# A change to a kernel

A Trainium2 kernel in Tile. Each change is traced through the code before it is run; then its result is given, and at the end why.

## The inputs

From the reference program:

~~~python
D_MODEL = 2048
BATCH = 1
SEQ = 128
DEPTH = 1
DEC_BATCH = 1
DEC_SEQ = 512
PAST_LEN = 256
GRID_W = 64
N_HEADS_A = 8
HEAD_K = 128
HEAD_V = 128
WIDTH_A = N_HEADS_A * HEAD_V
N_GROUPS_B = 8
GROUP_C = 128
WIDTH_B = N_GROUPS_B * GROUP_C
MIX_WIDTH = WIDTH_A + WIDTH_B
SGU_CHUNK = 128
DELTA_CHUNK = 64
SHORT_CONV = 5
FFN_CONV = 3
D_FF = 5632
N_MOD = 6
EPS = 1e-6
QK_WIDTH = N_HEADS_A * HEAD_K
QKV_WIDTH = 2 * QK_WIDTH + WIDTH_A
IN_OFFSETS = (QKV_WIDTH, QKV_WIDTH + WIDTH_A, QKV_WIDTH + WIDTH_A + 2 * N_HEADS_A,
              QKV_WIDTH + WIDTH_A + 4 * N_HEADS_A, QKV_WIDTH + WIDTH_A + 4 * N_HEADS_A + WIDTH_B)
P_IN = QKV_WIDTH + WIDTH_A + 4 * N_HEADS_A + 2 * WIDTH_B
kernel_name = "hybrid_gdn_gmlp_flow_step"
_first_inputs = setup_inputs
_narrow_inputs = setup_inputs
~~~

The reference program's inputs, by name, type and shape:

~~~text
x_prompt: float32 [1, 128, 2048]
x_sample: float32 [1, 512, 2048]
state_fwd: float32 [1, 1, 8, 128, 128]
state_bwd: float32 [1, 1, 8, 128, 128]
c: float32 [1, 2048]
c_ctx: float32 [2048]
w_ada: float32 [1, 2048, 12288]
b_ada: float32 [1, 12288]
norm1_w: float32 [1, 2048]
w_in: float32 [1, 2048, 6176]
conv_a_w: float32 [1, 1, 5, 3072]
a_log: float32 [1, 2, 8]
dt_bias: float32 [1, 2, 8]
gdn_norm_w: float32 [1, 128]
sgu_norm_w: float32 [1, 1024]
sgu_w: float32 [1, 8, 128, 128]
sgu_b: float32 [1, 8, 128]
w_out: float32 [1, 2048, 2048]
norm2_w: float32 [1, 2048]
w_up: float32 [1, 2048, 11264]
ffn_conv_w: float32 [1, 3, 3, 11264]
ffn_conv_b: float32 [1, 11264]
w_down: float32 [1, 5632, 2048]
final_norm_w: float32 [2048]
~~~

## The kernel

This version passes the check below. Parts that the changes do not touch are left out, as marked.

~~~python
from contextlib import ExitStack
import concourse.bass as bass
import concourse.tile as tile
from concourse import mybir
from concourse._compat import with_exitstack
F32 = mybir.dt.float32
F32R = mybir.dt.float32r
AF = mybir.ActivationFunctionType
ALU = mybir.AluOpType
PSUM = bass.MemoryType.PSUM
DRAM = bass.MemoryType.DRAM
D = 2048
KD = 16
TL, TC = 512, 128
T = TL + TC
HALF = 320
H = 8
NF = 44
EPS = 1e-6
CTX_OFF = 516
CONV_LEN = 644
ROWS, GW = 8, 64
NPAR = 5
SVAT = (1, 3, 5)
LOG = False
PACK = (("ident", 128), ("b_ada", 6 * KD), ("n1w", KD), ("n2w", KD), ("fnw", KD), ("dmask", 256), ("a_log", 16),
        ("dt_bias", 16), ("i16", 16), ("rmask", 2), ("lv", 32), ("nl32", 32), ("i32", 32), ("conv_a", 120),
        ("gdn_w", 1), ("sgu_nw", 8))
class Light:
    def __init__(self, gen, deps=(), lat=0.0):
        self.gen, self.deps, self.lat = gen, deps, lat
        self.ready, self.done = None, None
class Weave:
    def __init__(self):
        self.t = 0.0
        self.lights = []
        self.busy, self.used = {}, {}
    def charge(self, e, cost):
        self.busy[e] = max(self.busy.get(e, 0.0), self.t) + cost
        self.used[e] = cost
    def add(self, gen, deps=(), lat=0.0):
        x = Light(gen, deps, lat)
        self.lights.append(x)
        return x
    def _ready(self, x):
        if x.ready is None:
            if any(d.done is None for d in x.deps):
                return None
            x.ready = max([self.t if not x.deps else 0.0] + [d.done for d in x.deps]) + x.lat
        return x.ready
    def _advance(self, x):
        try:
            self.used = {}
            pe, lat = next(x.gen)
            self.t += pe
            x.ready = self.t
            for e, cost in self.used.items():
                if pe:
                    self.busy[e] = max(self.busy[e], self.t + 0.2 + cost)
                x.ready = max(x.ready, self.busy[e])
            x.ready += lat
        except StopIteration:
            x.done = self.t
            self.lights.remove(x)
    def poll(self):
        again = True
        while again:
            again = False
            for x in self.lights:
                r = self._ready(x)
                if r is not None and r <= self.t:
                    self._advance(x)
                    again = True
                    break
    def heavy(self, cost):
        self.t += cost
        self.poll()
    def finish(self, *xs):
        t0 = self.t
        while any(x.done is None for x in xs):
            rs = [(self._ready(x), n) for n, x in enumerate(self.lights)]
            r, n = min((r, n) for r, n in rs if r is not None)
            self.t = max(self.t, r)
            self._advance(self.lights[n])
        if LOG and self.t > t0 + 0.5:
            print(f"forced: {t0:.1f} -> {self.t:.1f}")
class Engine:
    def __init__(self, eng, wv, fixed, rate):
        self.eng, self.wv, self.fixed, self.rate = eng, wv, fixed, rate
    def __getattr__(self, name):
        f = getattr(self.eng, name)
        def call(**kw):
            n = 1
            for a in (kw["in_"] if name == "tensor_reduce" else kw["out"]).shape[1:]:
                n *= a
            self.wv.charge(self, self.fixed + n / self.rate)
            return f(**kw)
        return call
class Mark:
    def __init__(self, done=None):
        self.done = done
@with_exitstack
def hybrid_step_kernel(ctx: ExitStack, tc: tile.TileContext, i, o):
    nc = tc.nc
    wv = Weave()
    V, S = Engine(nc.vector, wv, 0.07, 960.0), Engine(nc.scalar, wv, 0.17, 1400.0)
    G, PE, SY = nc.gpsimd, nc.tensor, nc.sync
    ctx.enter_context(tc.manual_schedule())
    const = ctx.enter_context(tc.tile_pool(name="const", bufs=1))
    actp = ctx.enter_context(tc.tile_pool(name="act", bufs=16))
    wp = ctx.enter_context(tc.tile_pool(name="w", bufs=3))
    dram = ctx.enter_context(tc.tile_pool(name="dram", bufs=1, space=DRAM))
    psA = ctx.enter_context(tc.tile_pool(name="psA", bufs=2, space=PSUM))
    ps1 = ExitStack()
    psG = ps1.enter_context(tc.tile_pool(name="psG", bufs=3, space=PSUM))
    psB = ps1.enter_context(tc.tile_pool(name="psB", bufs=1, space=PSUM))
    def gbank():
        return psG.tile([128, 512], F32, tag="g", name="g")
    def cload(name, shape):
        t = const.tile(shape, F32, name=name)
        SY.dma_start(out=t, in_=i[name])
        return t
    reqs = []
    def want(src, n):
        reqs.append((src, n))
    KP = 512
    for e in range(8):
        want(i["w_sv0"][e], KP)
        if e >= 3:
            want(i["w_h"][e - 3, 0], KP)
    for j in range(NPAR):
        want(i["w_h"][j, 1], KP)
    for m in range(NPAR, 32):
        for hf in range(2):
            want(i["w_h"][m, hf], KP)
        if m % 4 == 3 and m // 4 in SVAT:
            u = SVAT.index(m // 4)
            for pc in range(8):
                for ci in ((u,) if u < 2 else (0, 1)):
                    want(i["w_sv12"][ci, pc], 272)
    for nm, n in (("w_u", 8), ("w_out", KD)):
        for m in range(n):
            for hf in range(2):
                want(i[nm][m, hf], KP)
    for g in range(NF // 4):
        for n in range(4):
            for m in (2 * (4 * g + n), 2 * (4 * g + n) + 1):
                for hf in range(2):
                    want(i["w_up"][m, hf], KP)
            if n == 0 and g:
                for dp in range(8):
                    want(i["w_down"][g - 1, dp], KP)
    for dp in range(8):
        want(i["w_down"][NF // 4 - 1, dp], KP)
    raws, pieces = {}, {}
    nxt = {"raw": 0, "conv": 0, "use": 0}
    def load_to(r):
        while nxt["raw"] <= min(r, len(reqs) - 1):
            src, n = reqs[nxt["raw"]]
            raw = wp.tile([128, 1024], F32, tag="wraw", name="wraw")
            SY.dma_start(out=raw[:, :2 * n], in_=src)
            raws[nxt["raw"]] = raw
            nxt["raw"] += 1
    def conv_to(p):
        while nxt["conv"] <= min(p, 2 * len(reqs) - 1):
# ... lines 166 to 169 left out
            hi = wp.tile([128, KP], F32R, tag="whi", name="whi", bufs=4)
            lo = wp.tile([128, KP], F32R, tag="wlo", name="wlo", bufs=4)
# ... lines 172 to 176 left out
            nxt["conv"] += 1
    def piece():
        p = nxt["use"]
        nxt["use"] += 1
        conv_to(p + 2)
        load_to(p // 2 + 2)
        return pieces.pop(p)
    def new_act(k):
        return (actp.tile([128, T + 2], F32R, tag="ahi", name=f"ahi{k}"),
                actp.tile([128, T + 2], F32R, tag="alo", name=f"alo{k}"))
    def split(src, k):
        hi, lo = new_act(k)
        S.activation(out=hi[:, :T], in_=src, func=AF.Copy)
        V.tensor_tensor(out=lo[:, :T], in0=src, in1=hi[:, :T].bitcast(F32), op=ALU.subtract)
        return hi, lo
    def mm3(outs, wh, wl, xs, first, last, ext=0):
        for n, (a, b) in enumerate(((wl, xs[0]), (wh, xs[1]), (wh, xs[0]))):
            for hh in range(2):
                c = slice(hh * HALF, (hh + 1) * HALF + hh * ext)
                PE.matmul(out=outs[hh], lhsT=a, rhs=b[:, c], start=first and n == 0, stop=last and n == 2)
    def kprod(outs, acts, k0, k1, first, last, ext=0):
        for k in range(k0, k1):
            if k % 4 == 0:
                hi, lo = piece()
            c = slice(k % 4 * 128, (k % 4 + 1) * 128)
            mm3(outs, hi[:, c], lo[:, c], acts[k], first and k == k0, last and k == k1 - 1, ext)
            yield 0.82
    def pa_tile():
        pt = psA.tile([128, 2, 512], F32, tag="pA", name="pA")
        return pt, [pt[:, 0, :HALF], pt[:, 1, :HALF]]
    def proj(acts, k0=0, k1=KD, after=None):
        pt, outs = pa_tile()
        for k, c in enumerate(kprod(outs, acts, k0, k1, True, True), k0):
            wv.heavy(c)
            if after is not None:
                after(k)
        return pt
    c_pad = cload("c_pad", [128, KD, 32])
    S.activation(out=c_pad, in_=c_pad, func=AF.Silu)
    mods = const.tile([128, 6, KD, 2], F32, name="mods")
    scm = const.tile([128, 2, KD, 2], F32, name="scm")
    CH = [[(0, 2 * e), (0, 2 * e + 1), (1, 2 * e), (1, 2 * e + 1)] for e in range(8)]
# ... lines 219 to 224 left out
    def ada_load_to(p, pool, last):
        while acur["n"] <= min(p, last):
            n = acur["n"]
            w = pool.tile([128, 2, 512], F32, tag="wada", name="wada")
            SY.dma_start(out=w, in_=i["w_ada"][n // 8, n % 8].rearrange("p (a b) -> p a b", a=2))
            aw[n] = w
            acur["n"] += 1
    def ada_piece(pa, ch, pc):
        w = aw.pop(ch * 8 + pc)
        for a in range(2):
            k = pc * 2 + a
            r = 32 * (k % 4)
            PE.matmul(out=pa[r:r + 32, :], lhsT=c_pad[:, k, :], rhs=w[:, a, :],
                      start=k < 4, stop=k >= 12, skip_group_check=True)
    def ada_finish(pa, ch, pool):
        asb = pool.tile([128, 512], F32, tag="asb", name="asb")
        S.activation(out=asb, in_=pa, func=AF.Copy)
        def rest():
            pm = pa
            for q in range(4):
                PE.transpose(out=pm[:, q * 128:(q + 1) * 128], in_=asb[:, q * 128:(q + 1) * 128],
                             identity=cs["ident"])
            am = pool.tile([128, 4, 2], F32, tag="am", name="am")
            V.tensor_reduce(out=am, in_=pm.rearrange("p (q g r) -> p q r g", q=4, g=4)[:, :, 0:2, :],
                            axis=mybir.AxisListType.X, op=ALU.add)
            runs = [(0, 4)] if CH[ch][0][0] == CH[ch][3][0] else [(0, 2), (2, 4)]
            for a, b in runs:
                m, k0 = CH[ch][a]
                ks = slice(k0, k0 + b - a)
                sh = [128, b - a, 2]
                V.tensor_tensor(out=mods[:, m, ks, :],
                                in0=am[:, a:b, :],
                                in1=cs["b_ada"][:, m, ks].unsqueeze(2).to_broadcast(sh), op=ALU.add)
                if m in (1, 4):
                    nw = cs["n1w" if m == 1 else "n2w"]
                    V.scalar_tensor_tensor(out=scm[:, m // 4, ks, :], in0=mods[:, m, ks, :], scalar=1.0,
                                           in1=nw[:, ks].unsqueeze(2).to_broadcast(sh),
                                           op0=ALU.add, op1=ALU.mult)
        return rest
    def ada_light(ch0, ch1, pool, spool, gap):
        for ch in range(ch0, ch1):
            pa = psB.tile([128, 512], F32, tag="pa", name="pa")
            for pc in range(8):
                ada_load_to(ch * 8 + pc + 1, pool, ch1 * 8 - 1)
                ada_piece(pa, ch, pc)
                yield 0.43, gap
            rest = ada_finish(pa, ch, spool)
            yield 0.0, 1.5
            rest()
            yield 0.43, gap
    def bcast_row(cols, get):
        a, b = get(), get()
        for c in range(5):
            PE.matmul(out=a[:, c * 128:(c + 1) * 128] if c < 4 else b[:, :128],
                      lhsT=cols[:, c:c + 1].to_broadcast([128, 128]), rhs=cs["ident"],
                      start=True, stop=True)
        return a, b
    def col_sums(acc, get):
        ps = get()
        for c in range(5):
            PE.matmul(out=ps[:, c:c + 1], lhsT=acc[:, c * 128:(c + 1) * 128], rhs=cs["ones"][:, 0:1],
                      start=True, stop=True)
        return ps
    def rsqrt5(ps, scale, eps, pool):
        r = pool.tile([128, 5], F32, tag="rs", name="rs")
        V.tensor_scalar(out=r, in0=ps[:, 0:5], scalar1=scale, scalar2=eps, op0=ALU.mult, op1=ALU.add)
        r2 = pool.tile([128, 5], F32, tag="rs2", name="rs2")
        G.tensor_tensor(out=r2, in0=r, in1=cs["mhalf"][:, 0:5], op=ALU.pow)
        return r2
    def sumsq(acc, src, first, pool, tag="sq"):
        if first:
            S.activation(out=acc, in_=src, func=AF.Square)
        else:
            sq = pool.tile([128, T], F32, tag=tag, name="sq")
            S.activation(out=sq, in_=src, func=AF.Square)
            V.tensor_tensor(out=acc, in0=acc, in1=sq, op=ALU.add)
    svss = const.tile([128, 5, 3], F32, name="svss")
    rsv = const.tile([128, 5], F32, name="rsv")
    def sv_outs(n, get):
        a0, _ = pa_tile()
        a1, _ = pa_tile()
        g = get()
        return [a0[:, 0, :n], a0[:, 1, :n], a1[:, 0, :n], a1[:, 1, :n], g[:, :n]]
    def sv_k(outs, k, acts, wts, n):
        hi, lo = wts
        for t in range(5):
            tk = slice(t * 128, (t + 1) * 128)
            xh, xl = acts[k][0][:, tk], acts[k][1][:, tk]
            PE.matmul(out=outs[t], lhsT=xh, rhs=lo, start=k == 0, stop=False)
            PE.matmul(out=outs[t], lhsT=xh, rhs=hi, start=False, stop=False)
            PE.matmul(out=outs[t], lhsT=xl, rhs=hi, start=False, stop=k == KD - 1)
            yield 3 * n / 2400.0
    def sv_finish(outs, ci, col0, n, skip, get):
        for t in range(5):
            g = get()[:, :n]
            S.activation(out=g, in_=outs[t][:, skip:skip + n], func=AF.Gelu_apprx_tanh)
            G.dma_start(out=svd[:, t, col0:col0 + n], in_=g)
            S.activation(out=outs[t][:, skip:skip + n], in_=g, func=AF.Square, accum_out=svss[:, t, ci:ci + 1])
    mixd = dram.tile([KD, 128, T], F32, name="mixd")
    svd = dram.tile([128, 5, 1024], F32, name="svd")
    gcd = dram.tile([80, 128], F32, name="gcd")
    pard = dram.tile([NPAR, 128, 2, HALF], F32, name="pard")
    abr = const.tile([128, 5, 32], F32, name="abr")
    hs = []
    with tc.tile_pool(name="start", bufs=1) as sp, tc.tile_pool(name="start2", bufs=2) as sp2, \
            tc.tile_pool(name="start7", bufs=6) as sp7:
        xs, xq = [], []
        for q in range(4):
            t = sp.tile([128, 4, T], F32, name=f"xq{q}")
            SY.dma_start(out=t, in_=i["xT"][:, q * 4:(q + 1) * 4, :])
            xq.append(t)
        pk = const.tile([128, sum(n for _, n in PACK)], F32, name="pk")
# ... lines 337 to 345 left out
        for nm, v, n in (("ones", 1.0, 128), ("half", 0.5, 8), ("mhalf", -0.5, 8)):
            cs[nm] = const.tile([128, n], F32, name=nm)
            nc.vector.memset(cs[nm], v)
        acc = sp.tile([128, T], F32, name="acc")
# ... lines 350 to 353 left out
        pa0 = psB.tile([128, 512], F32, tag="pa", name="pa")
        for pc in range(2):
# ... lines 356 to 359 left out
        bcs = sp.tile([128, T], F32, name="bcs")
        V.tensor_copy(out=bcs[:, :TL], in_=bc[0])
        V.tensor_copy(out=bcs[:, TL:], in_=bc[1][:, :TC])
        for k in range(2):
            V.tensor_tensor(out=xs[k], in0=xs[k], in1=bcs, op=ALU.mult)
        def modulate_k(k):
            x = xs[k]
            if k > 1:
                V.tensor_tensor(out=x, in0=x, in1=bcs, op=ALU.mult)
            for seg, r in ((slice(0, TL), 0), (slice(TL, T), 1)):
                V.tensor_scalar(out=x[:, seg], in0=x[:, seg], scalar1=scm[:, 0, k, r:r + 1],
                                scalar2=mods[:, 0, k, r:r + 1], op0=ALU.mult, op1=ALU.add)
            hs.append(split(x, k))
        pend = []
        outs = None
        def half_tile(j):
            pt, po = pa_half()
            for _ in kprod(po, hs, 0, 8, True, True):
                yield
            par = wp.tile([128, 1024], F32, tag="wraw", name="par")[:, 0:T].rearrange("p (a b) -> p a b", a=2)
            for hh in range(2):
                S.activation(out=par[:, hh, :], in_=pt[hh][:, :HALF], func=AF.Copy)
            G.dma_start(out=pard[j], in_=par)
        def pa_half():
            pt = [gbank(), gbank()]
            return pt, [p[:, :HALF] for p in pt]
        gq = []
        def g0():
            gq.append(0)
            return xq[3].rearrange("p a b -> p (a b)")[:, 480 * len(gq) - 480:480 * len(gq)]
        def sv_stage(e):
            for a in range(2):
                wts = piece()
                for _ in sv_k(outs, 2 * e + a, hs, wts, KP):
                    yield
            if e == 7:
                for t in range(5):
                    V.tensor_copy(out=abr[:, t, :], in_=outs[t][:, 0:32])
                sv_finish(outs, 0, 0, 480, 32, g0)
            if e >= 3:
                yield from half_tile(e - 3)
        def work(n):
            for _ in range(n):
                while pend:
                    if next(pend[0], 1) is None:
                        break
                    pend.pop(0)
        for e in range(8):
            pa = psB.tile([128, 512], F32, tag="pa", name="pa") if e else pa0
            for pc in range(8):
                if e or pc > 1:
                    ada_load_to(e * 8 + pc + 4, sp7, 63)
                    ada_piece(pa, e, pc)
                if pc == 3 and e:
                    if outs is None:
                        outs = sv_outs(KP, gbank)
                    pend.append(sv_stage(e - 1))
                work(3)
            rest = ada_finish(pa, e, sp2)
            work(2)
            rest()
            modulate_k(2 * e)
            modulate_k(2 * e + 1)
        pend.append(sv_stage(7))
        for p in pend:
            for _ in p:
                pass
    gate = {}
    for nm in ("gc", "neg", "es", "egl", "beta"):
        gate[nm] = const.tile([128, 5, 2, H], F32, name=nm)
    dmask = cs["dmask"]
    def gates(gp):
        tri = hp.tile([128, 10, 128], F32, tag="DT", name="tri")[:, 0:4, :]
        G.dma_start(out=tri, in_=i["tri"])
        alog, dtb = cs["a_log"], cs["dt_bias"]
        yield 0.0, 0.0
        a = gp.tile([128, 5, 16], F32, name="a")
        V.tensor_tensor(out=a, in0=abr[:, :, 0:16], in1=dtb.unsqueeze(1).to_broadcast([128, 5, 16]),
                        op=ALU.add)
        e = gp.tile([128, 5, 16], F32, name="e")
        S.activation(out=e, in_=a, func=AF.Abs)
        S.activation(out=e, in_=e, func=AF.Exp, scale=-1.0)
        z = gp.tile([128, 5, 16], F32, name="z")
        V.tensor_scalar(out=z, in0=e, scalar1=2.0, scalar2=None, op0=ALU.add)
        V.reciprocal(out=z, in_=z)
        V.tensor_tensor(out=z, in0=z, in1=e, op=ALU.mult)
        z2 = gp.tile([128, 5, 16], F32, name="z2")
        V.tensor_tensor(out=z2, in0=z, in1=z, op=ALU.mult)
        p = gp.tile([128, 5, 16], F32, name="p")
        V.tensor_scalar(out=p, in0=z2, scalar1=1.0 / 17, scalar2=None, op0=ALU.mult)
        for n in (15, 13, 11, 9, 7, 5, 3):
            V.scalar_tensor_tensor(out=p, in0=p, scalar=1.0 / n, in1=z2, op0=ALU.add, op1=ALU.mult)
        V.scalar_tensor_tensor(out=p, in0=p, scalar=1.0, in1=z, op0=ALU.add, op1=ALU.mult)
        V.tensor_scalar(out=a, in0=a, scalar1=0.0, scalar2=None, op0=ALU.max)
        V.scalar_tensor_tensor(out=a, in0=p, scalar=2.0, in1=a, op0=ALU.mult, op1=ALU.add)
        S.activation(out=alog, in_=alog, func=AF.Exp)
        gl = gp.tile([128, 5, 2, H], F32, name="gl")
        V.scalar_tensor_tensor(out=gl.rearrange("p c d h -> p c (d h)"), in0=a, scalar=-1.0,
                               in1=alog.unsqueeze(1).to_broadcast([128, 5, 16]),
                               op0=ALU.mult, op1=ALU.mult)
        b = gate["beta"].rearrange("p c d h -> p c (d h)")
        S.activation(out=b, in_=abr[:, :, 16:32], func=AF.Exp, scale=-1.0)
        V.tensor_scalar(out=b, in0=b, scalar1=1.0, scalar2=None, op0=ALU.add)
        V.reciprocal(out=b, in_=b)
        yield 0.0, 9.0
        ps = gbank()
        pv = [ps[:, j * 80:(j + 1) * 80].rearrange("p (c d h) -> p c d h", c=5, d=2) for j in range(3)]
        for d in range(2):
            PE.matmul(out=pv[0][:, :, d, :], lhsT=tri[:, d, :], rhs=gl[:, :, d, :], start=True, stop=True)
            PE.matmul(out=pv[1][:, :, d, :], lhsT=tri[:, 2 + d, :], rhs=gl[:, :, d, :], start=True, stop=True)
        PE.matmul(out=pv[2], lhsT=cs["ones"], rhs=gl, start=True, stop=True)
        V.tensor_copy(out=gate["gc"], in_=pv[0])
        ghc = gp.tile([128, H, 5, 2], F32, name="ghc")
        for d in range(2):
            V.tensor_copy(out=ghc[:, :, :, d], in_=gate["gc"][:, :, d, :].rearrange("p c h -> p h c"))
        S.activation(out=gate["neg"], in_=pv[0], func=AF.Exp)
        V.tensor_scalar(out=gate["neg"], in0=gate["neg"], scalar1=-1.0, scalar2=None, op0=ALU.mult)
        S.activation(out=gate["es"], in_=pv[1], func=AF.Exp)
        S.activation(out=gate["egl"], in_=pv[2], func=AF.Exp)
        yield 1.1, 2.5
        pt = gbank()
        PE.transpose(out=pt[:80, :128], in_=ghc.rearrange("p h c d -> p (h c d)"), identity=cs["ident"])
        gr = hp.tile([128, 128], F32, tag="sqk", name="gr")[:80, :]
        V.tensor_copy(out=gr, in_=pt[:80, :128])
        G.dma_start(out=gcd, in_=gr)
        yield 0.1, 0.0
    hd = ExitStack()
    hp = hd.enter_context(tc.tile_pool(name="hd", bufs=1))
    hp2 = hd.enter_context(tc.tile_pool(name="hd2", bufs=2))
# ... lines 489 to 491 left out
    for n in range(2):
        pd = hp.tile([128, 648], F32, name=f"pad{n}")
        G.memset(pd, 0.0)
        pads.append(pd)
    UF = hp.tile([128, 10, 128], F32, name="UF")
    G.memset(UF, 0.0)
    T64 = hp.tile([128, 5, 64], F32, name="T64")
    G.memset(T64, 0.0)
    npad = [0]
    def off(c):
        return c * 128 if c < 4 else CTX_OFF
    def blk(b):
        return slice(32 * b, 32 * b + 32)
# ... lines 505 to 508 left out
    def load_part(j):
        t = wp.tile([128, 1024], F32, tag="wraw", name="part")[:, 0:T].rearrange("p (a b) -> p a b", a=2)
        SY.dma_start(out=t, in_=pard[j])
        return t
    def out_gate(pt, sg, j):
        src = pt[:, :, :HALF]
        if j < NPAR:
            part = load_part(j)
            yield 0.0, 3.0
            V.tensor_tensor(out=part, in0=src, in1=part, op=ALU.add)
            src = part
        S.activation(out=sg.rearrange("p (a b) -> p a b", a=2), in_=src, func=AF.Silu)
        yield 0.0, 0.0
    def conv(pt, idx, dst, j):
        part = None
        if j < NPAR:
# ... lines 525 to 534 left out
        V.tensor_scalar(out=dst, in0=pd[:, 0:CONV_LEN], scalar1=cw[:, idx, 0:1], scalar2=None, op0=ALU.mult)
# ... lines 536 to 539 left out
        S.activation(out=dst, in_=dst, func=AF.Silu)
    dload, tailed = {}, [Mark() for _ in range(H)]
    def delta_load(h):
        S0 = hp.tile([128, 2, 128], F32, tag="S0", name="S0", bufs=2)
        G.dma_start(out=S0, in_=i["states"][:, h].rearrange("d p e -> p d e"))
        R = hp.tile([128, 10, 128], F32, tag="LT", name="Rr")
        G.dma_start(out=R, in_=gcd[10 * h:10 * h + 10, :].rearrange("u t -> (u t)").unsqueeze(0)
                    .to_broadcast([128, 1280]).rearrange("p (u t) -> p u t", u=10))
        dload[h] = (S0, R)
    def delta(h, KQ, Vt, sg, vfree, tails):
# ... lines 550 to 552 left out
        Kt = hp.tile([128, 5, 128], F32, tag="Kt", name="Kt")
        Vn = hp.tile([128, 5, 128], F32, tag="Vn", name="Vn")
        pk, pc = gbank(), gbank()
# ... lines 556 to 562 left out
        V.tensor_copy(out=Kt[:, 0:4, :], in_=pk.rearrange("p (c t) -> p c t", c=4))
        V.tensor_copy(out=Kt[:, 4, :], in_=pc[:, 0:128])
        vfree.done = wv.t
        ssk = hp.tile([128, 5], F32, tag="ssk", name="ssk")
        sqk = hp.tile([128, 128], F32, tag="sqk", name="sqk")
        for c in range(5):
            S.activation(out=sqk, in_=Kt[:, c, :], func=AF.Square, accum_out=ssk[:, c:c + 1])
        DT = hp.tile([128, 10, 128], F32, tag="DT", name="DT")
# ... lines 571 to 575 left out
        S.activation(out=DT, in_=DT, func=AF.Exp)
        V.tensor_scalar(out=ssk, in0=ssk, scalar1=EPS, scalar2=None, op0=ALU.add)
        nk = hp.tile([128, 5], F32, tag="nk", name="nk")
        G.tensor_tensor(out=nk, in0=ssk, in1=cs["half"][:, 0:5], op=ALU.pow)
        rk = hp.tile([128, 5], F32, tag="rk", name="rk")
        V.reciprocal(out=rk, in_=ssk)
        rb = hp.tile([128, 5, 2], F32, tag="rb", name="rb")
        V.tensor_tensor(out=rb, in0=beh, in1=rk.unsqueeze(2).to_broadcast([128, 5, 2]), op=ALU.mult)
        rbs = hp.tile([128, 5, 2], F32, tag="rbs", name="rbs")
        V.tensor_tensor(out=rbs, in0=rb, in1=esh, op=ALU.mult)
        for c in range(5):
            S.activation(out=Vn[:, c, :], in_=ovs[c], func=AF.Copy, scale=nk[:, c:c + 1])
        R = hp.tile([128, 8, 128], F32, tag="R", name="R")
        S.activation(out=R, in_=Rr[:, 0:8, :], func=AF.Exp)
        yield 1.1, -1.0
        LT = hp.tile([128, 10, 128], F32, tag="LT", name="LT")
# ... lines 592 to 607 left out
        Ls = hp.tile([128, 10, 32], F32, tag="s1", name="Ls")
# ... lines 609 to 611 left out
        V.tensor_tensor(out=Ls, in0=Ls, in1=i32.unsqueeze(1).to_broadcast([128, 10, 32]), op=ALU.add)
        Ll = hp.tile([128, 10, 32], F32, tag="s3", name="Ll")
        V.transpose(out=Ll[:, 0::2, :], in_=Ls[:, 0::2, :])
        S.activation(out=Ll[:, 1::2, :], in_=Ls[:, 1::2, :], func=AF.Copy)
        Lr = hp.tile([128, 10, 32], F32, tag="s2", name="Lr")
        V.transpose(out=Lr, in_=Ll)
        Lc = hp.tile([128, 10, 16], F32, tag="Lc", name="Lc")
        V.tensor_scalar(out=Lc, in0=Ll[:, :, 0:16], scalar1=rmask[:, 0:1], scalar2=None, op0=ALU.mult)
        V.scalar_tensor_tensor(out=Lc, in0=Ll[:, :, 16:32], scalar=rmask[:, 1:2], in1=Lc,
                               op0=ALU.mult, op1=ALU.add)
        W16 = hp.tile([128, 10, 16], F32, tag="W16", name="W16")
        tm = hp.tile([128, 10, 16], F32, tag="tm", name="tm")
        V.tensor_copy(out=W16, in_=i16.unsqueeze(1).to_broadcast([128, 10, 16]))
        def row(r):
            t = hp.tile([128, 10, 16], F32, tag="Lrow", name="Lrow", bufs=2)
            if r < 16:
                V.stream_shuffle(out=t[:, :, :r + 1], in_=Lc[:, :, :r + 1], mask=[r] * 16 + [16 + r] * 16)
            return t
# ... lines 630 to 637 left out
        scan = hp.tile([128, 20, 128], F32, tag="scan", name="scan")
        W = hp.tile([128, 10, 32], F32, tag="W", name="W")
        V.tensor_scalar(out=W[:, :, 0:16], in0=W16, scalar1=rmask[:, 0:1], scalar2=None, op0=ALU.mult)
        V.tensor_scalar(out=W[:, :, 16:32], in0=W16, scalar1=rmask[:, 1:2], scalar2=None, op0=ALU.mult)
        X = hp.tile([128, 10, 32], F32, tag="X", name="X")
        V.transpose(out=X, in_=W)
        yield 0.0, 0.3
        def quads(a, b):
            ps = gbank()
            p3 = ps[:, 0:320].rearrange("p (u t) -> p u t", u=10)
            for u in range(10):
                for q in range(4):
                    PE.matmul(out=p3[blk(q), u, :], lhsT=a[blk(q), u, :], rhs=b[blk(q), u, :],
                              start=True, stop=True)
            return p3
        p3 = quads(Lr, X)
        P = hp.tile([128, 10, 32], F32, tag="s1", name="P")
        V.tensor_tensor(out=P, in0=p3, in1=lv.unsqueeze(1).to_broadcast([128, 10, 32]), op=ALU.mult)
# ... lines 656 to 659 left out
        S.activation(out=KQ[:, 1, :], in_=KQ[:, 1, :], func=AF.Square)
        p3 = quads(W, P)
        Tt = hp.tile([128, 10, 32], F32, tag="s2", name="Tt")
        Uu = hp.tile([128, 10, 32], F32, tag="s3", name="Uu")
        V.tensor_tensor(out=Tt[:, 0::2, :], in0=X[:, 0::2, :], in1=p3[:, 0::2, :], op=ALU.add)
        V.tensor_tensor(out=Uu[:, 1::2, :], in0=X[:, 1::2, :], in1=p3[:, 1::2, :], op=ALU.add)
        V.transpose(out=Tt[:, 1::2, :], in_=Uu[:, 1::2, :])
        V.transpose(out=Uu[:, 0::2, :], in_=Tt[:, 0::2, :])
# ... lines 668 to 675 left out
        Q = hp.tile([128, 5, 32], F32, tag="Q", name="Q")
        V.tensor_copy(out=Q, in_=p3)
# ... lines 678 to 708 left out
        Q6 = hp.tile([128, 5, 64], F32, tag="Q6", name="Q6")
        V.tensor_copy(out=Q6, in_=p3)
# ... lines 711 to 717 left out
        S.mul(out=UF[halves[0], 0::2, halves[1]], in_=p3[halves[0]], mul=-1.0)
        V.tensor_scalar(out=UF[halves[1], 1::2, halves[0]], in0=p3[halves[1]], scalar1=-1.0,
                        scalar2=None, op0=ALU.mult)
# ... lines 721 to 723 left out
        nst = hp.tile([128, 2, 128], F32, tag="nst", name="nst")
        sts = {0: S0[:, 0, :], 7: S0[:, 1, :]}
        for s in range(5):
            cd = [(s, 0), (3 - s, 1)] if s < 4 else [(4, 0), (4, 1)]
            pss, rr, vds = [], [], []
            for c, d in cd:
                ps = gbank()
                pss.append(ps)
                if s < 4:
                    PE.matmul(out=ps[:, 0:128], lhsT=KQ[:, 0, off(c):off(c) + 128], rhs=sts[2 * c + d],
                              start=True, stop=True)
                    r = hp.tile([128, 128], F32, tag=f"r{d}", name="r")
# ... lines 736 to 742 left out
            for n, (c, d) in enumerate(cd):
                PE.matmul(out=pss[n][:, 128:256], lhsT=UF[:, 2 * c + d, :], rhs=rr[n], start=True, stop=True)
                if s != 3:
                    vd = hp.tile([128, 128], F32, tag=f"vd{d}", name="vd")
# ... lines 747 to 764 left out
        G.dma_start(out=o["states"][:, h].rearrange("d p e -> p d e"), in_=nst)
        po, pc = gbank(), gbank()
        for c in range(5):
            oo = po[:, c * 128:(c + 1) * 128] if c < 4 else pc[:, 0:128]
            mms = [(scan[:, 8 + 2 * c + d, :], DT[:, 2 * c + d, :]) for d in range(2)]
            if c < 4:
                mms += [(sts[2 * c + d], R[:, 2 * c + d, :]) for d in range(2)]
            for n, (a, b) in enumerate(mms):
                PE.matmul(out=oo, lhsT=a, rhs=b, start=n == 0, stop=n == len(mms) - 1)
        tails.append(wv.add(delta_tail(h, KQ, sg, scan, po, pc)))
        yield 3.9, 0.0
    def delta_tail(h, KQ, sg, scan, po, pc):
        y = scan[:, 0:5, :].rearrange("p a b -> p (a b)")
        for seg, pp in ((slice(0, TL), po), (slice(TL, T), pc[:, 0:TC])):
            S.activation(out=y[:, seg], in_=pp, func=AF.Square)
            V.scalar_tensor_tensor(out=sg[:, seg], in0=pp, scalar=gw, in1=sg[:, seg],
                                   op0=ALU.mult, op1=ALU.mult)
# ... lines 782 to 789 left out
        V.tensor_tensor(out=sg[:, :TL], in0=sg[:, :TL], in1=b0, op=ALU.mult)
        V.tensor_tensor(out=sg[:, TL:], in0=sg[:, TL:], in1=b1[:, :TC], op=ALU.mult)
        G.dma_start(out=mixd[h], in_=sg)
        tailed[h].done = wv.t
        yield 1.1, 0.0
    def sv_unit(u):
        if u < 2:
            a0, a1 = pa_tile()[0], pa_tile()[0]
            outs = [a0[:, 0, :272], a0[:, 1, :272], a1[:, 0, :272], a1[:, 1, :272]]
            jobs = [(k, (u,), range(4)) for k in range(KD)]
        else:
            a0 = pa_tile()[0]
            outs = [a0[:, 0, :272], a0[:, 1, :272]]
            jobs = [(2 * pc + a, (ci,), (4,)) for pc in range(8) for ci in range(2) for a in range(2)]
        for k, (ci,), ts in jobs:
            hi, lo = piece()
            for t in ts:
                out = outs[t] if u < 2 else outs[ci]
                xh, xl = (x[:, t * 128:(t + 1) * 128] for x in hs[k])
                PE.matmul(out=out, lhsT=xh, rhs=lo, start=k == 0, stop=False)
                PE.matmul(out=out, lhsT=xh, rhs=hi, start=False, stop=False)
                PE.matmul(out=out, lhsT=xl, rhs=hi, start=False, stop=k == KD - 1)
                wv.heavy(0.345)
        gs = []
        for n in range(0, len(outs), 2):
            g = wp.tile([128, 1024], F32, tag="wraw", name="svg")[:, 0:544].rearrange("p (a b) -> p a b", a=2)
            for a in range(2):
                S.activation(out=g[:, a, :], in_=outs[n + a], func=AF.Gelu_apprx_tanh)
            dst = svd[:, n:n + 2, 480 + 272 * u:752 + 272 * u] if u < 2 else \
                svd[:, 4, 480:1024].rearrange("p (a b) -> p a b", a=2)
            G.dma_start(out=dst, in_=g)
            gs += [g[:, 0, :], g[:, 1, :]]
        junk = gbank()[:, :272]
        for n, g in enumerate(gs):
            t, ci = (n, 1 + u) if u < 2 else (4, 1 + n)
            S.activation(out=junk, in_=g, func=AF.Square, accum_out=svss[:, t, ci:ci + 1])
    def sv_norm():
        yield 0.0, 3.0
        rs = hp.tile([128, 5], F32, name="rs_sv")
        V.tensor_reduce(out=rs, in_=svss, axis=mybir.AxisListType.X, op=ALU.add)
        V.tensor_scalar(out=rs, in0=rs, scalar1=1.0 / 1024, scalar2=EPS, op0=ALU.mult, op1=ALU.add)
        G.tensor_tensor(out=rsv, in0=rs, in1=cs["mhalf"][:, 0:5], op=ALU.pow)
        yield 0.0, 1.5
    wv.busy.clear()
    gpool = hd.enter_context(tc.tile_pool(name="gates", bufs=1))
    lg = wv.add(gates(gpool), [Mark(0.0)], 4.0)
    wv.poll()
    deltas, vfree, tails = [], [], []
    for h in range(H):
# ... lines 839 to 841 left out
        KQ = hp2.tile([128, 2, CONV_LEN], F32, tag="KQ", name="KQ")
        Vt = hp.tile([128, CONV_LEN], F32, tag="V", name="V")
        sg = hp2.tile([128, T], F32, tag="sg", name="sg")
        cl = []
        for j, dst in enumerate((KQ[:, 1, :], KQ[:, 0, :], Vt, None)):
            pt = proj(hs, 0 if 4 * h + j >= NPAR else 8)
            if h == 0 and j == 0:
                la = wv.add(ada_light(8, 20, hp2, hp, 5.6))
            if j < 3:
                cl.append(wv.add(conv(pt, 3 * h + j, dst, 4 * h + j), cl[-1:] + (vfree[-1:] if j == 2 else [])))
                wv.poll()
            else:
                cl.append(wv.add(out_gate(pt, sg, 4 * h + j)))
                wv.poll()
        deps = cl + [lg] + deltas[-1:]
        vfree.append(Mark())
        if h == 0:
            wv.finish(lg)
            delta_load(0)
        deltas.append(wv.add(delta(h, KQ, Vt, sg, vfree[-1], tails), deps, 0.3))
        if LOG:
            print(f"head {h} projected at {wv.t:.1f}", [d.done and round(d.done) for d in deltas])
        if h in SVAT:
            sv_unit(SVAT.index(h))
        if h == SVAT[2]:
            ln = wv.add(sv_norm())
    def sgu(g, pt):
        ug = hp.tile([128, CONV_LEN], F32, tag="V", name="ug")[:, 0:T]
        S.activation(out=ug.rearrange("p (a b) -> p a b", a=2), in_=pt[:, :, :HALF], func=AF.Gelu_apprx_tanh)
        sv = wp.tile([128, 1024], F32, tag="wraw", name="sv")[:, 0:T].rearrange("p (t c) -> p t c", t=5)
        SY.dma_start(out=sv, in_=svd[:, :, g * 128:(g + 1) * 128])
        wb = hp2.tile([128, 2, 128], F32, tag="sgwb", name="sgwb")
        SY.dma_start(out=wb, in_=i["sgu_wb"][:, g])
        yield 0.0, 4.0
        V.tensor_tensor(out=sv, in0=sv, in1=rsv.unsqueeze(2).to_broadcast([128, 5, 128]), op=ALU.mult)
        yield 0.0, 1.0
        pa, pb = gbank(), gbank()
        for t in range(5):
            PE.matmul(out=pa[:, t * 128:(t + 1) * 128] if t < 4 else pb[:, 0:128],
                      lhsT=sv[:, t, :], rhs=wb[:, 0, :], start=True, stop=True)
        mf = early[g % 2] if g < EARLY else holds[8 + g]
        mt = mf.rearrange("p (t i) -> p t i", t=5)
        V.scalar_tensor_tensor(out=mt[:, 0:4, :], in0=pa.rearrange("p (t i) -> p t i", t=4),
                               scalar=snw[:, g:g + 1],
                               in1=wb[:, 1, :].unsqueeze(1).to_broadcast([128, 4, 128]),
                               op0=ALU.mult, op1=ALU.add)
        V.scalar_tensor_tensor(out=mt[:, 4, :], in0=pb[:, 0:128], scalar=snw[:, g:g + 1],
                               in1=wb[:, 1, :], op0=ALU.mult, op1=ALU.add)
        V.tensor_tensor(out=mf, in0=mf, in1=ug, op=ALU.mult)
        if g < EARLY:
            G.dma_start(out=mixd[8 + g], in_=mf)
        yield 1.1, 0.0
    EARLY = 5
    early, holds, ms, sgs = [], [], [], []
    def early_alloc():
        t = hp2.tile([128, 2, CONV_LEN], F32, tag="KQ", name="mixe")
        early.extend(t[:, a, 0:T] for a in range(2))
        yield 0.0, 0.0
    def mix_load():
        for t in (hp.tile([128, 20, 128], F32, tag="scan", name="mixh"), hp.tile([128, 10, 128], F32, tag="LT", name="mixh"),
                  hp.tile([128, 10, 128], F32, tag="DT", name="mixh"), UF):
            t = t.rearrange("p a b -> p (a b)").rearrange("p (a b) -> p a b", b=T)
            holds.extend(t[:, a, :] for a in range(t.shape[1]))
        t = hp2.tile([128, 2, CONV_LEN], F32, tag="KQ", name="mixh")
        holds.extend(t[:, a, 0:T] for a in range(2))
        holds.append(hp.tile([128, 5, 128], F32, tag="Kt", name="mixh").rearrange("p a b -> p (a b)"))
        holds.extend(early)
        holds.append(hp.tile([128, 5, 128], F32, tag="Vn", name="mixh").rearrange("p a b -> p (a b)"))
# ... lines 910 to 912 left out
    def mix_load2():
        for k in range(8, 8 + EARLY):
            (SY if k < 7 + EARLY else G).dma_start(out=holds[k], in_=mixd[k])
        yield 0.0, 0.0
    def mix_split(k):
        if k < 14:
            ms.append(split(holds[k], k))
# ... lines 920 to 932 left out
    def mix_last(k):
        if k == 14:
            wv.finish(sgs[7])
            ms.append(split(holds[15], 15))
    pt0 = proj(ms, after=mix_last)
    hd.close()
    x1p = ctx.enter_context(tc.tile_pool(name="x1", bufs=1))
    fp = ctx.enter_context(tc.tile_pool(name="ff", bufs=1))
    fp2 = ctx.enter_context(tc.tile_pool(name="ff2", bufs=2))
    x1, h2 = [], []
    fcw = fp.tile([128, 2 * NF, 9], F32, name="fcw")
    SY.dma_start(out=fcw, in_=i["ffn_w"])
    fcb = fp.tile([128, 2 * NF], F32, name="fcb")
    SY.dma_start(out=fcb, in_=i["ffn_b"])
    NP = (ROWS + 2) * (GW + 2)
    fpads = []
    for n in range(2):
        pd = fp.tile([128, NP + TC + 2], F32, name=f"fpad{n}")
        G.memset(pd, 0.0)
        fpads.append(pd)
    def residual(pt, k, m):
        x = x1[k]
        for seg, hh, b, r in ((slice(0, HALF), 0, slice(0, HALF), 0),
                              (slice(HALF, TL), 1, slice(0, TL - HALF), 0),
                              (slice(TL, T), 1, slice(TL - HALF, HALF), 1)):
            V.scalar_tensor_tensor(out=x[:, seg], in0=pt[:, hh, b], scalar=mods[:, m, k, r:r + 1],
                                   in1=x[:, seg], op0=ALU.mult, op1=ALU.add)
    def h2_split(k):
        hi, lo = new_act(k)
        for seg, r in ((slice(0, TL), 0), (slice(TL, T), 1)):
            sc = scm[:, 1, k, r:r + 1]
            S.activation(out=hi[:, seg], in_=x1[k][:, seg], func=AF.Copy, scale=sc)
            V.scalar_tensor_tensor(out=lo[:, seg], in0=x1[k][:, seg], scalar=sc,
                                   in1=hi[:, seg].bitcast(F32), op0=ALU.mult, op1=ALU.subtract)
        V.tensor_copy(out=hi[:, T:], in_=mods[:, 3, k, :])
        V.tensor_tensor(out=lo[:, T:], in0=mods[:, 3, k, :], in1=hi[:, T:].bitcast(F32), op=ALU.subtract)
        h2.append((hi, lo))
    with tc.tile_pool(name="ada2", bufs=2) as ap2, tc.tile_pool(name="ada1", bufs=1) as ap1:
        la = wv.add(ada_light(20, 24, ap2, ap1, 4.4))
        acc = fp.tile([128, T], F32, tag="bcs", name="acc")
        for k in range(KD):
            x = x1p.tile([128, T], F32, name=f"x1_{k}")
# ... lines 975 to 988 left out
    def norm2():
        yield 0.0, 10.0
        r2 = rsqrt5(col_sums(acc, gbank), 1.0 / D, EPS, fp)
        yield 0.6, 2.6
        bc = bcast_row(r2, gbank)
        bcs = fp.tile([128, T], F32, tag="bcs", name="bcs")
        S.activation(out=bcs[:, :TL], in_=bc[0], func=AF.Copy)
        S.activation(out=bcs[:, TL:], in_=bc[1][:, :TC], func=AF.Copy)
        bcss.append(bcs)
        yield 1.1, 0.0
    ln2 = wv.add(norm2())
    with tc.tile_pool(name="gg", bufs=5) as ggp:
        def up(m, tag):
            pt, _ = pa_tile()
            for c in kprod([pt[:, 0, :HALF], pt[:, 1, :HALF + 2]], h2, 0, KD, True, True, 2):
                wv.heavy(c)
            acc = fp2.tile([128, T], F32, tag=tag, name=tag)
            return acc, wv.add(upconv(m, pt, acc), [ln2])
        def upconv(m, pt, acc):
# ... lines 1008 to 1011 left out
            wsh = fp2.tile([128, 2], F32, tag="wsh", name="wsh")
# ... lines 1013 to 1042 left out
        def gate_mul(gt, vl, hi, lo):
            S.activation(out=gt, in_=gt, func=AF.Silu)
            yield 0.0, 0.8
            V.tensor_tensor(out=vl, in0=gt, in1=vl, op=ALU.mult)
            S.activation(out=hi, in_=vl, func=AF.Copy)
            yield 0.0, 0.8
            V.tensor_tensor(out=lo, in0=vl, in1=hi.bitcast(F32), op=ALU.subtract)
        def gated(n):
            gt, l1 = up(2 * n, "gt")
            vl, l2 = up(2 * n + 1, "vl")
            hi = ggp.tile([128, T], F32R, tag="ghi", name="ghi")
            lo = ggp.tile([128, T], F32R, tag="glo", name="glo")
            return (hi, lo), wv.add(gate_mul(gt, vl, hi, lo), [l1, l2], 0.0)
        def down(g, gs, ls):
            def part(d, q0, q1):
                (hi, lo), pt = ws[d], pts[d]
                for q in range(q0, q1):
                    c = slice(q * 128, (q + 1) * 128)
                    mm3([pt[:, 0, :HALF], pt[:, 1, :HALF]], hi[:, c], lo[:, c], gs[q], q == 0, q == 3)
                    wv.heavy(0.82)
# ... lines 1063 to 1065 left out
            for d in range(KD):
                if d not in ws:
                    for e in range(d, max(d + 1, early)):
                        ws[e] = piece()
                        pts[e] = psD.tile([128, 2, 512], F32, tag="d", name="d")
# ... lines 1071 to 1079 left out
        for g in range(NF // 4):
            cur = []
            for n in range(4):
                cur.append(gated(4 * g + n))
                if g == 0 and n == 0:
                    wv.finish(ln2)
                    ps1.close()
                    psD = ctx.enter_context(tc.tile_pool(name="psD", bufs=2, space=PSUM))
# ... lines 1088 to 1091 left out
        facc = fp.tile([128, T], F32, tag="bcs", name="facc")
# ... lines 1093 to 1098 left out
        bcs = fp.tile([128, T], F32, tag="bcs", name="rf")
        S.activation(out=bcs[:, :TL], in_=bc[0], func=AF.Copy)
        V.tensor_copy(out=bcs[:, TL:], in_=bc[1][:, :TC])
# ... lines 1102 to 1104 left out
OUTS = {"y": (128, KD, T), "states": (2, H, 128, 128)}
def layout(**x):
# ... lines 1107 to 1109 left out
    A = {}
# ... lines 1111 to 1127 left out
    def tiles(w):
        n = w.shape[1] // 128
        return w.reshape(2, 8, 128, n, 128).transpose(3, 0, 2, 1, 4).reshape(n, 2, 128, 1024)
    A["w_h"] = tiles(w[:, :4096]).reshape(4, 8, 2, 128, 1024).transpose(1, 0, 2, 3, 4).reshape(32, 2, 128, 1024)
    A["w_u"] = tiles(w[:, 4128:5152])
    def rows(w):
        return w.reshape(8, 2, 128, w.shape[1]).transpose(0, 2, 1, 3).reshape(8, 128, -1)
# ... lines 1135 to 1168 left out
def kernel(**inputs):
# ... lines 1170 to 1174 left out
    ins = {k: nc.dram_tensor(f"in_{k}", v.shape, F32, kind="ExternalInput").ap() for k, v in arrays.items()}
    outs = {k: nc.dram_tensor(f"out_{k}", s, F32, kind="ExternalOutput").ap() for k, s in OUTS.items()}
# ... lines 1177 to 1183 left out
~~~

## The check

Each version is built for the chip and then run in the instruction-level simulator with its race detector on. The run must end, and the outputs must be finite and agree with the reference within bounds. A version can fail by a data race, a semaphore race, a deadlock, NaN or inf, wrong values, a read of memory that it has not written, or a refusal by the build. The simulator fills memory that was never written with NaN and refuses most reads of bytes that still belong to an earlier tile. Tile gives a tile its slot at its first write; tiles of one tag take their slots in the order in which the code first writes them, while other ready work may be reordered; a deadlock over slots is found when the kernel is built. The race detector takes semaphore waits and drains, with what follows from them, as order. Queue order serves between TensorE's matmuls and transposes, except in the row-tile case below; on another engine it does not order a compute instruction's write after an earlier compute instruction's read, whatever the distance. It also counts as data races, when nothing orders them, two engines on one PSUM bank and 32-partition quadrant, reads included; two matmuls from different row tiles of one tiling mode into one bank and quadrant; and two Pool instructions in which different Q7 cores both read or both write the same 16 partitions, the cores being counted from each operand's start partition. A wait on an engine's compute instruction covers its earlier compute instructions. Most reads of SBUF or PSUM bytes last written under another tensor's name are refused, padding included.

## Change 1, to the kernel above

~~~diff
--- before.py
+++ after.py
@@ -21,7 +21,7 @@
 CONV_LEN = 644
 ROWS, GW = 8, 64
 NPAR = 5
-SVAT = (1, 3, 5)
+SVAT = (1, 4)
 LOG = False
 PACK = (("ident", 128), ("b_ada", 6 * KD), ("n1w", KD), ("n2w", KD), ("fnw", KD), ("dmask", 256), ("a_log", 16),
         ("dt_bias", 16), ("i16", 16), ("rmask", 2), ("lv", 32), ("nl32", 32), ("i32", 32), ("conv_a", 120),
@@ -136,8 +136,7 @@
         if m % 4 == 3 and m // 4 in SVAT:
             u = SVAT.index(m // 4)
             for pc in range(8):
-                for ci in ((u,) if u < 2 else (0, 1)):
-                    want(i["w_sv12"][ci, pc], 272)
+                want(i["w_sv12"][u, pc], 272)
     for nm, n in (("w_u", 8), ("w_out", KD)):
         for m in range(n):
             for hf in range(2):
@@ -261,8 +260,12 @@
                                            in1=nw[:, ks].unsqueeze(2).to_broadcast(sh),
                                            op0=ALU.add, op1=ALU.mult)
         return rest
+    hold = [False, False]
     def ada_light(ch0, ch1, pool, spool, gap):
         for ch in range(ch0, ch1):
+            while hold[0]:
+                yield 0.0, 1.0
+            hold[1] = True
             pa = psB.tile([128, 512], F32, tag="pa", name="pa")
             for pc in range(8):
                 ada_load_to(ch * 8 + pc + 1, pool, ch1 * 8 - 1)
@@ -271,6 +274,7 @@
             rest = ada_finish(pa, ch, spool)
             yield 0.0, 1.5
             rest()
+            hold[1] = False
             yield 0.43, gap
     def bcast_row(cols, get):
         a, b = get(), get()
@@ -428,24 +432,21 @@
     for nm in ("gc", "neg", "es", "egl", "beta"):
         gate[nm] = const.tile([128, 5, 2, H], F32, name=nm)
     dmask = cs["dmask"]
-    def gates(gp):
+    def gates():
+        tmp = hp.tile([128, 2, 272], F32, tag="svg", name="gtmp").rearrange("p a b -> p (a b)")
+        a, e, z, z2, p, gl = (tmp[:, 80 * n:80 * n + 80].rearrange("p (c x) -> p c x", c=5) for n in range(6))
         tri = hp.tile([128, 10, 128], F32, tag="DT", name="tri")[:, 0:4, :]
         G.dma_start(out=tri, in_=i["tri"])
         alog, dtb = cs["a_log"], cs["dt_bias"]
         yield 0.0, 0.0
-        a = gp.tile([128, 5, 16], F32, name="a")
         V.tensor_tensor(out=a, in0=abr[:, :, 0:16], in1=dtb.unsqueeze(1).to_broadcast([128, 5, 16]),
                         op=ALU.add)
-        e = gp.tile([128, 5, 16], F32, name="e")
         S.activation(out=e, in_=a, func=AF.Abs)
         S.activation(out=e, in_=e, func=AF.Exp, scale=-1.0)
-        z = gp.tile([128, 5, 16], F32, name="z")
         V.tensor_scalar(out=z, in0=e, scalar1=2.0, scalar2=None, op0=ALU.add)
         V.reciprocal(out=z, in_=z)
         V.tensor_tensor(out=z, in0=z, in1=e, op=ALU.mult)
-        z2 = gp.tile([128, 5, 16], F32, name="z2")
         V.tensor_tensor(out=z2, in0=z, in1=z, op=ALU.mult)
-        p = gp.tile([128, 5, 16], F32, name="p")
         V.tensor_scalar(out=p, in0=z2, scalar1=1.0 / 17, scalar2=None, op0=ALU.mult)
         for n in (15, 13, 11, 9, 7, 5, 3):
             V.scalar_tensor_tensor(out=p, in0=p, scalar=1.0 / n, in1=z2, op0=ALU.add, op1=ALU.mult)
@@ -453,10 +454,10 @@
         V.tensor_scalar(out=a, in0=a, scalar1=0.0, scalar2=None, op0=ALU.max)
         V.scalar_tensor_tensor(out=a, in0=p, scalar=2.0, in1=a, op0=ALU.mult, op1=ALU.add)
         S.activation(out=alog, in_=alog, func=AF.Exp)
-        gl = gp.tile([128, 5, 2, H], F32, name="gl")
-        V.scalar_tensor_tensor(out=gl.rearrange("p c d h -> p c (d h)"), in0=a, scalar=-1.0,
+        V.scalar_tensor_tensor(out=gl, in0=a, scalar=-1.0,
                                in1=alog.unsqueeze(1).to_broadcast([128, 5, 16]),
                                op0=ALU.mult, op1=ALU.mult)
+        gl = gl.rearrange("p c (d h) -> p c d h", d=2)
         b = gate["beta"].rearrange("p c d h -> p c (d h)")
         S.activation(out=b, in_=abr[:, :, 16:32], func=AF.Exp, scale=-1.0)
         V.tensor_scalar(out=b, in0=b, scalar1=1.0, scalar2=None, op0=ALU.add)
@@ -469,7 +470,7 @@
             PE.matmul(out=pv[1][:, :, d, :], lhsT=tri[:, 2 + d, :], rhs=gl[:, :, d, :], start=True, stop=True)
         PE.matmul(out=pv[2], lhsT=cs["ones"], rhs=gl, start=True, stop=True)
         V.tensor_copy(out=gate["gc"], in_=pv[0])
-        ghc = gp.tile([128, H, 5, 2], F32, name="ghc")
+        ghc = tmp[:, 80:160].rearrange("p (h c d) -> p h c d", h=H, c=5)
         for d in range(2):
             V.tensor_copy(out=ghc[:, :, :, d], in_=gate["gc"][:, :, d, :].rearrange("p c h -> p h c"))
         S.activation(out=gate["neg"], in_=pv[0], func=AF.Exp)
@@ -793,36 +794,28 @@
         tailed[h].done = wv.t
         yield 1.1, 0.0
     def sv_unit(u):
-        if u < 2:
-            a0, a1 = pa_tile()[0], pa_tile()[0]
-            outs = [a0[:, 0, :272], a0[:, 1, :272], a1[:, 0, :272], a1[:, 1, :272]]
-            jobs = [(k, (u,), range(4)) for k in range(KD)]
-        else:
-            a0 = pa_tile()[0]
-            outs = [a0[:, 0, :272], a0[:, 1, :272]]
-            jobs = [(2 * pc + a, (ci,), (4,)) for pc in range(8) for ci in range(2) for a in range(2)]
-        for k, (ci,), ts in jobs:
-            hi, lo = piece()
-            for t in ts:
-                out = outs[t] if u < 2 else outs[ci]
-                xh, xl = (x[:, t * 128:(t + 1) * 128] for x in hs[k])
-                PE.matmul(out=out, lhsT=xh, rhs=lo, start=k == 0, stop=False)
-                PE.matmul(out=out, lhsT=xh, rhs=hi, start=False, stop=False)
-                PE.matmul(out=out, lhsT=xl, rhs=hi, start=False, stop=k == KD - 1)
-                wv.heavy(0.345)
+        hold[0] = True
+        while hold[1]:
+            wv._advance(la)
+        outs = [t[:, a, :272] for t in (pa_tile()[0], pa_tile()[0]) for a in range(2)]
+        outs.append(psB.tile([128, 512], F32, tag="pa", name="pa")[:, :272])
+        for k in range(KD):
+            for c in sv_k(outs, k, hs, piece(), 272):
+                wv.heavy(c)
         gs = []
-        for n in range(0, len(outs), 2):
-            g = wp.tile([128, 1024], F32, tag="wraw", name="svg")[:, 0:544].rearrange("p (a b) -> p a b", a=2)
-            for a in range(2):
+        for n, m in ((0, 3), (3, 2)):
+            if n == 0:
+                g = wp.tile([128, 1024], F32, tag="wraw", name="svg")[:, 0:816].rearrange("p (a b) -> p a b", a=3)
+            else:
+                g = hp.tile([128, 2, 272], F32, tag="svg", name="svg")
+            for a in range(m):
                 S.activation(out=g[:, a, :], in_=outs[n + a], func=AF.Gelu_apprx_tanh)
-            dst = svd[:, n:n + 2, 480 + 272 * u:752 + 272 * u] if u < 2 else \
-                svd[:, 4, 480:1024].rearrange("p (a b) -> p a b", a=2)
-            G.dma_start(out=dst, in_=g)
-            gs += [g[:, 0, :], g[:, 1, :]]
+                gs.append(g[:, a, :])
+            G.dma_start(out=svd[:, n:n + m, 480 + 272 * u:752 + 272 * u], in_=g[:, 0:m, :])
+        hold[0] = False
         junk = gbank()[:, :272]
-        for n, g in enumerate(gs):
-            t, ci = (n, 1 + u) if u < 2 else (4, 1 + n)
-            S.activation(out=junk, in_=g, func=AF.Square, accum_out=svss[:, t, ci:ci + 1])
+        for t, g in enumerate(gs):
+            S.activation(out=junk, in_=g, func=AF.Square, accum_out=svss[:, t, 1 + u:2 + u])
     def sv_norm():
         yield 0.0, 3.0
         rs = hp.tile([128, 5], F32, name="rs_sv")
@@ -831,8 +824,7 @@
         G.tensor_tensor(out=rsv, in0=rs, in1=cs["mhalf"][:, 0:5], op=ALU.pow)
         yield 0.0, 1.5
     wv.busy.clear()
-    gpool = hd.enter_context(tc.tile_pool(name="gates", bufs=1))
-    lg = wv.add(gates(gpool), [Mark(0.0)], 4.0)
+    lg = wv.add(gates(), [Mark(0.0)], 4.0)
     wv.poll()
     deltas, vfree, tails = [], [], []
     for h in range(H):
@@ -863,7 +855,7 @@
             print(f"head {h} projected at {wv.t:.1f}", [d.done and round(d.done) for d in deltas])
         if h in SVAT:
             sv_unit(SVAT.index(h))
-        if h == SVAT[2]:
+        if h == SVAT[1]:
             ln = wv.add(sv_norm())
     def sgu(g, pt):
         ug = hp.tile([128, CONV_LEN], F32, tag="V", name="ug")[:, 0:T]
~~~

### Trace

1. Hunks in order.
   - `SVAT` goes from three entries to `(1, 4)`.
   - The request list asks for `w_sv12[u, pc]` once per unit.
   - `hold` is added and `ada_light` polls and sets it (psB tag `pa`, one slot).
   - `gates` loses its pool and carves six views and `ghc` out of one hp tile of tag `svg`, [128, 2, 272].
   - `sv_unit` is rewritten: two psA tiles plus one psB tile, five outputs through `sv_k`, one `wraw` tile and one `svg` tile, writes to `svd` and `svss`.
   - The `gates` pool is dropped.
   - `ln` is added at `SVAT[1]`.

2. Weight order. Requests for heads 1 and 4 come after m = 7 and m = 19, each followed by 8 requests of n = 272. A request makes two pieces (`2 * n` columns), so a unit has 16 pieces. `for k in range(KD)` calls `piece()` 16 times, after the four projections of head 1 or 4. Head 1 uses m = 4 to 7: for j = 0 only the second half is taken (m = 4 < NPAR), which matches the list `w_h[j, 1]`. Head 4 uses m = 16 to 19. The streams stay in step. Pairing is k = 2·pc + a, as in the removed `jobs`, which for u < 2 also took one piece per k.

3. Do the outputs fit? `outs` are a0 bank 0, a0 bank 1, a1 bank 0, a1 bank 1 and the psB bank, each 272 of 512 columns. In `sv_k`, t = 0, k = 0: the first matmul has `start=True`, the next two False; at k = 15 the third has `stop=True`. Five groups are open, each alone in its bank, so no group's clearing of the written-bits reaches another, which is what the Trainium skill's PSUM page requires of groups sharing a bank and quadrant. The previous row of `pa` data in the psB bank is overwritten at k = 0. Token columns are t·128, t to 4, ending at 640, inside T + 2.

4. The single psB slot. Can `ada_light` hold it half-used while `sv_unit` asks for it? `sv_unit` sets `hold[0] = True` and runs `while hold[1]: wv._advance(la)`. `la` exists since head 0.
   - Mid-chunk at pc = 3: each advance issues one more piece until pc = 7, then `ada_finish`, then `rest()`, then `hold[1] = False` and the yield. The loop leaves with every reader of the old `pa` issued.
   - If `la` stands between chunks, `hold[1]` is False and the loop does nothing.
   - If `la` is finished, `hold[1]` was cleared in its last chunk, so `next` is not called on a dead generator.

   During the unit, `heavy` polls; `la` meets `while hold[0]` and yields `0.0, 1.0`, so its ready time moves past `t` and `poll` ends. No `finish` runs inside the unit in printed lines, so there is no spin.

5. Release of that slot. The last access of `outs[4]` is the Gelu on ScalarE, issued before `hold[0] = False`. The next chunk's first `ada_piece` therefore waits for a ScalarE read already issued, which itself waits only for earlier matmuls. In the other direction the unit's first write at k = 0, t = 4 waits for VectorE's `tensor_reduce` of `pm`, issued inside `rest()`. No cycle.

6. Does the forced advance jam the SP queue? `ada_load_to(p + 1)` is written before piece p. With two `wada` slots in hp2, load p + 1 waits for piece p − 1, already issued on the TensorE queue. Raw loads queued later on SP wait for conversions issued earlier. Everything points backwards.

7. psA at the units. `a0` takes the slot of j = 2, `a1` that of j = 3. Both must have their readers issued.
   - `out_gate` for 4h + 3 = 7 and 19 is not below NPAR, so it emits at the poll straight after its projection.
   - `conv` of j = 2 depends on the previous head's `vfree`, that is on delta(h − 1) having begun and copied `Kt`. For head 4 this is delta(3), which waits for delta(2).

   Could delta(2) still be pending at the end of head 4? That would make a matmul of the unit wait on a read issued later. A head costs 4 × 16 × 0.82 = 52 µs of heavy time plus light work; delta(2) has all of head 3 to finish. What changes is slack: head 3 no longer gains about 22 µs, while head 1's unit grows to 16 × 5 × 0.34 = 27 µs. Lines 839 to 841 and much of `delta` are left out, so exact lag cannot be computed; this remains a small risk.

8. `gates` views. Six slices of 80 end at 480, inside 544. `(c x)` with c = 5 gives x = 16, equal to the old [128, 5, 16]. `gl` is written as (5, 16) and then viewed as (5, 2, 8), which is the old `c (d h)` order. `pv[2]` takes 80 contiguous columns.

   Does `ghc` at 80:160 destroy `e` early? The last read of `e` is `z * e`, before `p` is built, hence well before the copies; `gl` at 400:480 is untouched and `a` at 0:80 too. The two strided copies d = 0, 1 fill all 8·5·2 = 80 columns before the transpose. These are one tile, so overlap is tracked and no bytes change name.

9. Tag `svg`. First tile is `gtmp`; its last reader is the transpose of `ghc`. `wv.finish(lg)` at head 0 issues it before head 1's unit writes `svg`. The second unit's tile waits for the first's DMA and Square reads, all issued earlier. Space: the removed pool held seven tiles of 320 bytes, 2240; the new tile is 2176. No growth.

10. Evacuation.
    - (n, m) = (0, 3): `wraw` columns 0:816, inside 1024.
    - (3, 2): `svg`, two rows.
    - Destinations are 480:752 for u = 0 and 752:1024 for u = 1, rows 0:3 and 3:5; together with column block 0:480 they cover `svd`.

    The old t = 4 write put ci = 0 and 1 at the same columns, so values keep their places. Only one `wraw` slot is taken where two or one were taken. At the last piece only raw r + 2 is unconverted, so a slot comes free without future work.

11. `svss`. Unit u writes column 1 + u for t = 0 to 4; `sv_finish` wrote column 0. All 15 entries exist before `sv_norm`, which is added after unit 1 at head 4. `junk` is a separate gbank, read by nobody. ScalarE reads SBUF and writes PSUM in fp32, which is legal.

12. Weighing. No printed line gives a fault. The riskiest new access is the fifth output in the psB slot shared with `ada_light`; `while hold[1]: wv._advance(la)` together with `while hold[0]` closes it. The leftover doubt is the schedule shift at psA and in unseen lines, which would show as a slot deadlock. A pass is forecast.

Verdict before the run: it passes the check (chance of passing: 87 in 100).

### Result

The version passed the check.

## Why change 1 passed

A near version deadlocked:

~~~text
DeadlockException: Deadlock detected!
Tile svg_4451 (needed by I-4452, InstActivation from kernel.py::97) is waiting for a slot of tag 'wraw' of pool 'w' (bufs=3); all of that tag's slots are held by svg_4443, svg_4447, wraw_4330.
Tile pa_4476 (needed by I-4479, InstMatmult from kernel.py::236) is waiting for a slot of tag 'pa' (without tag= or offset=, a tile's tag is its name) of pool 'psB' (bufs=1); all of that tag's slots are held by pa_3761.
If the tiles on a line above must be live at the same time, raise bufs= for their tag or give some of them another tag.
  line 1171, in kernel: with tile.TileContext(nc) as tc:
~~~

From that version to this one (the hunks that bear on the fault; 5 others are left out):

~~~diff
--- before.py
+++ after.py
@@ -807,7 +804,9 @@
                 wv.heavy(c)
         gs = []
-        for n in (0, 2, 4):
-            g = wp.tile([128, 1024], F32, tag="wraw", name="svg")[:, 0:544].rearrange("p (a b) -> p a b", a=2)
-            m = min(2, 5 - n)
+        for n, m in ((0, 3), (3, 2)):
+            if n == 0:
+                g = wp.tile([128, 1024], F32, tag="wraw", name="svg")[:, 0:816].rearrange("p (a b) -> p a b", a=3)
+            else:
+                g = hp.tile([128, 2, 272], F32, tag="svg", name="svg")
             for a in range(m):
                 S.activation(out=g[:, a, :], in_=outs[n + a], func=AF.Gelu_apprx_tanh)
~~~

The tightest place is the evacuation of `sv_unit`, which borrows slots of tag `wraw` (bufs=3). After the unit's last `piece()`, `conv_to(p + 2)` has converted everything through raw r + 1, and `load_to(p // 2 + 2)` has loaded raw r + 2, whose conversion comes later. That leaves two slots. Each `g` stays live until its Square, and the Squares follow all the Gelus.

The near version took a `wraw` tile for each of `(0, 2, 4)`: three plus one held raw makes four. Its message shows this: `svg_4451`, needed by activation I-4452, waits while `svg_4443`, `svg_4447` and `wraw_4330` hold the tag. The Squares that free the first two stand behind that Gelu on ScalarE. Likely `pa_3761` is the unit's fifth output, which the same Gelu must read, so `pa_4476` is a consequence.

Here `for n, m in ((0, 3), (3, 2)):` puts three outputs into one `wraw` tile, and `g = hp.tile([128, 2, 272], F32, tag="svg", name="svg")` puts the other two elsewhere. One plus one fits three. The old kernel was protected by having four or two outputs per unit, so at most two `svg` tiles.

The deciding rule, slots held until the last access, comes from code and message.

On a chip. No chip run of this version is shown, and a pass in the simulator leaves that open.

The trace in hindsight. The forecast was right. One clause is false: step 5 says the Gelu on `outs[4]` waits only for earlier matmuls, but here it also stands on ScalarE behind the Gelu on `outs[3]`, which as the first write of their tile `g` waits for its slot; in the near version the Gelu on `outs[4]` was itself the first write of its `g`, and that wait held the psB slot; the conclusion of step 5 holds because here that slot is freed by work issued earlier. Step 10 decided it: one `wraw` tile per unit, with only raw r + 2 unconverted. It spoke of one slot coming free without setting the two simultaneous tiles, one `svg` and raw r + 2, against bufs=3, but the conclusion holds. Recounted: 16 × 5 × 0.34 = 27.2, 16 × 4 × 0.345 = 22.08, 7 × 320 = 2240, 2 × 272 × 4 = 2176, and 15 entries of `svss`. Step 7 left the lag of `delta` open because its lines are partly left out; the pass settles that no psA deadlock arises. Step 10 also leaned on `conv_to`, partly left out. Steps 4 and 5 on the shared psB slot agree with the result.

To carry over. When a unit borrows slots from a streaming tag, add the tiles it keeps live until its last read to the prefetched tiles not yet consumed, and compare the sum with bufs.
